# A change to a kernel

A Trainium2 kernel in Tile. Each change is traced through the code before it is run; then its result is given, and at the end why.

## The inputs

From the reference program:

~~~python
D_MODEL = 2048
BATCH = 1
SEQ = 256
DEPTH = 2
FOX_HEADS = 8
FOX_HEAD_DIM = 128
FOX_WIDTH = FOX_HEADS * FOX_HEAD_DIM
Q_BLOCK = 128
SSM_WIDTH = D_MODEL // 2
SSM_GROUP = 16
SSM_GROUPS = SSM_WIDTH // SSM_GROUP
SSM_STATE = 64
SWA_HEAD_DIM = 64
SWA_Q_HEADS = D_MODEL // SWA_HEAD_DIM
SWA_Q_PER_KV = 8
SWA_KV_HEADS = SWA_Q_HEADS // SWA_Q_PER_KV
WINDOW = 128
SWA_BLOCK = WINDOW
ROT_DIM = SWA_HEAD_DIM // 4
ROPE_THETA = 500000.0
D_FF = ((8 * D_MODEL + 3 * 256 - 1) // (3 * 256)) * 256
DEEPNORM_ALPHA = (2 * DEPTH) ** 0.25
DEEPNORM_BETA = (8 * DEPTH) ** -0.25
LN_EPS = 1e-5
N_EVEN = (DEPTH + 1) // 2
N_ODD = DEPTH // 2
EVEN_IN = 3 * FOX_WIDTH + FOX_HEADS + SSM_WIDTH
ODD_IN = (SWA_Q_HEADS + 2 * SWA_KV_HEADS) * SWA_HEAD_DIM
kernel_name = 'hybrid_fox_s5_swa_deepnorm_adaln'
~~~

The reference program's inputs, by name, type and shape:

~~~text
x: float32 [1, 256, 2048]
c: float32 [1, 2048]
positions: int32 [1, 256]
w_in_ab: float32 [1, 2048, 4104]
b_forget: float32 [1, 8]
ssm_lambda_re: float32 [1, 64, 64]
ssm_lambda_im: float32 [1, 64, 64]
ssm_log_dt: float32 [1, 64]
ssm_b_re: float32 [1, 64, 64, 16]
ssm_b_im: float32 [1, 64, 64, 16]
ssm_c_re: float32 [1, 64, 16, 64]
ssm_c_im: float32 [1, 64, 16, 64]
ssm_d: float32 [1, 64, 16]
w_glu: float32 [1, 1024, 1024]
b_glu: float32 [1, 1024]
w_out_ab: float32 [1, 2048, 2048]
w_in_c: float32 [1, 2048, 2560]
attn_sinks: float32 [1, 32]
w_out_c: float32 [1, 2048, 2048]
w_ada: float32 [2, 2048, 12288]
b_ada: float32 [2, 12288]
ln_mix_g: float32 [2, 2048]
ln_mix_b: float32 [2, 2048]
ln_ffn_g: float32 [2, 2048]
ln_ffn_b: float32 [2, 2048]
w_ffn_gate: float32 [2, 2048, 5632]
w_ffn_up: float32 [2, 2048, 5632]
w_ffn_down: float32 [2, 5632, 2048]
~~~

## The kernel

This version passes the check below. Parts that the changes do not touch are left out, as marked.

~~~python
import math
from collections import deque
from contextlib import ExitStack
import numpy as np
import concourse.bass as bass
import concourse.tile as tile
from concourse import mybir
F32 = mybir.dt.float32
F32R = mybir.dt.float32r
I32 = mybir.dt.int32
AF = mybir.ActivationFunctionType
ALU = mybir.AluOpType
PSUM = bass.MemoryType.PSUM
T = 256
D = 2048
KT = D // 128
ALPHA = 4.0 ** 0.25
EPS = 1e-5
NEG = -1.0e30
MAGIC = 12582912.0
TWO_PI_LO = 6.283185
SLOT = 2048
RING = 4
NSPLIT = 3
LOOK = NSPLIT - 1
UNIT = 8
AB_Q, AB_K, AB_V, AB_U = 0, 8, 16, 24
C_SEL = dict(ident=0, rot=128, foxm=256, swam=640, jrow=1024, m8=1088, m2=1096, invf=1098, sgn=1099)
C_WIDTH = 1100
V_BADA, V_LN, V_BGLU, V_D = 0, 192, 320, 328
V_WIDTH = 336
def _start_tiles():
    return [AB_U + i for i in range(8)] + [AB_K + i for i in range(4)]
def _k_outer(kts, ots):
    return [(k, o) for k in kts for o in ots]
def _o_outer(kts, ots):
    return [(k, o) for o in ots for k in kts]
# ... lines 38 to 68 left out
_ADA_AT = {
    "k2": [(0, 2)], "v": [(0, 2)], "q": [(0, 2)],
}
def _ada_plan(ph):
    groups = [
        (["k2", "v", "q", "glu", "o0"], [(0, 2), (0, 4), (0, 3)], 12),
        (["g00", "d00", "g01", "d01"], [(0, 5), (1, 1), (1, 0), (1, 2), (1, 4)], 24),
        (["c1", "cv", "c2", "o1"], [(1, 3)], 24),
        (["g10", "d10", "g11", "d11"], [(1, 5)], 190),
    ]
    return groups
def _pieces(tiles):
    return [tiles[i:i + 16] for i in range(0, len(tiles), 16)]
class Group:
    def __init__(self, ctx, phase, gi, tiles, mode, nslots, wide=False):
        self.ctx, self.phase, self.gi, self.mode = ctx, phase, gi, mode
        self.tiles = tiles
# ... lines 86 to 88 left out
        self.slot = {}
        for k, o in tiles:
            if o not in self.slot:
                self.slot[o] = len(self.slot)
        self.wide = wide
        self.banks = {}
        self.started = set()
    def bank(self, b):
        if b not in self.banks:
            self.banks[b] = self.ctx.acc()
        return self.banks[b]
class Ctx:
    def __init__(self, tc, I, out, es):
        self.tc, self.I, self.out = tc, I, out
        nc = self.nc = tc.nc
        self.const = es.enter_context(tc.tile_pool(name="const", bufs=1))
        self.ringp = es.enter_context(tc.tile_pool(name="ring", bufs=RING))
        self.wp = es.enter_context(tc.tile_pool(name="wp", bufs=NSPLIT))
        self.ar = es.enter_context(tc.tile_pool(name="ar", bufs=1))
        self.ps = es.enter_context(tc.tile_pool(name="ps", bufs=4, space=PSUM))
        self.px = es.enter_context(tc.tile_pool(name="px", bufs=1, space=PSUM))
        self.free_aux = deque(range(4))
        self.n = 0
        self.done = set()
        self.pending = deque()
        self.active = []
# ... lines 115 to 120 left out
    def name(self, s):
        self.n += 1
        return f"{s}_{self.n}"
    def slot(self, i, dtype=F32, s="sl"):
        return self.ar.tile([128, SLOT], dtype, tag=f"a{i}", name=self.name(s))
    def acc(self):
        return self.ps.tile([128, 512], F32, tag="acc", name=self.name("acc"))
    def aux_get(self):
        i = self.free_aux.popleft()
        return i, self.px.tile([128, 512], F32, tag=f"aux{i}", name=self.name("aux"))
    def aux_put(self, i):
        self.free_aux.append(i)
    def small(self, w, s, dtype=F32, p=128):
        return self.const.tile([p, w], dtype, name=self.name(s))
    def later(self, n, fn):
        self.due.append((self.clock + n, fn))
    def run_due(self, all_=False):
        while True:
            ready = [d for d in self.due if all_ or d[0] <= self.clock]
            if not ready:
                return
            self.due = [d for d in self.due if not (all_ or d[0] <= self.clock)]
            for _, fn in ready:
                fn()
    def job(self, name, gen, now=False):
        if now:
            self.active.append((name, gen))
        else:
            self.pending.append((name, gen))
    def bg(self):
        while self.pending and len(self.active) < self.max_active:
            self.active.append(self.pending.popleft())
        for e in list(self.active):
            try:
                next(e[1])
            except StopIteration:
                self.active.remove(e)
                self.done.add(e[0])
    def need(self, name):
        n = 0
        while name not in self.done:
            self.bg()
            n += 1
            assert n < 1000, name
    def add_piece(self, src, width):
        self.pieces.append((src, width))
        return len(self.pieces) - 1
    def dma_to(self, n):
        while self.issued <= min(n, len(self.pieces) - 1):
            src, width = self.pieces[self.issued]
            t = self.ringp.tile([128, 2048], F32, tag="w", name=self.name("w"))
            self.nc.sync.dma_start(t[:, :width], src)
            self.ptiles[self.issued] = t
            self.issued += 1
    def release_piece(self, i):
        del self.ptiles[i]
        self.dma_to(i + RING)
    def split(self, src, n):
        nc = self.nc
        wh = self.wp.tile([128, UNIT * 128], F32R, tag="wh", name=self.name("wh"))
        wl = self.wp.tile([128, UNIT * 128], F32R, tag="wl", name=self.name("wl"))
        nc.scalar.copy(wh[:, :n], src)
        nc.vector.tensor_sub(wl[:, :n], src, wh[:, :n].bitcast(F32))
        return wh, wl
def build(tc, I, out):
    nc = tc.nc
    V, A, PE, G = nc.vector, nc.scalar, nc.tensor, nc.gpsimd
    with ExitStack() as es:
        c = Ctx(tc, I, out, es)
        es.enter_context(tc.manual_schedule())
        cT = c.small(KT, "cT")
        nc.sync.dma_start(cT, I["cT"])
        vec = c.small(V_WIDTH, "vec")
        x_lo, x_hi = c.slot(4, s="x"), c.slot(5, s="x")
        xs = [x_lo.rearrange("p (t n) -> p t n", n=T), x_hi.rearrange("p (t n) -> p t n", n=T)]
        nc.scalar.dma_start(vec, I["vec"])
        nc.scalar.dma_start(x_lo, I["xT"][0])
        cst = c.small(C_WIDTH, "cst")
        nc.gpsimd.dma_start(cst, I["cst"])
        ident = cst[:, 0:128]
# ... lines 201 to 207 left out
        sgn = cst[:, 1099:1100]
        wf = c.small(KT * 8, "wf")
        nc.scalar.dma_start(wf, I["wf"])
        s5p = c.small(96, "s5p")
        nc.scalar.dma_start(s5p, I["s5p"])
        bfo = c.small(1, "bfo", p=8)
        nc.scalar.dma_start(bfo, I["bfo"])
        snk = c.small(32, "snk")
        nc.scalar.dma_start(snk, I["snk"])
        ones = c.small(128, "ones")
        V.memset(ones, 1.0)
        hpi = c.small(1, "hpi")
        V.memset(hpi, math.pi / 2)
        epst = c.small(1, "epst")
        V.memset(epst, EPS)
        cs = c.small(KT, "cs")
        A.activation(cs, cT, AF.Silu)
        bada = [vec[:, V_BADA + 96 * l:V_BADA + 96 * l + 96] for l in range(2)]
        for l in range(2):
            for s in (1, 4):
                V.tensor_scalar(bada[l][:, 16 * s:16 * s + 16], bada[l][:, 16 * s:16 * s + 16], 1.0, None, op0=ALU.add)
        mod = [c.small(96, f"mod{l}") for l in range(2)]
        def mvec(l, v):
            return mod[l][:, 16 * v:16 * v + 16]
        def lnv(l, kind, gb):
            o = V_LN + ((l * 2 + kind) * 2 + gb) * 16
            return vec[:, o:o + 16]
        bglu = vec[:, V_BGLU:V_BGLU + 8]
        dsk = vec[:, V_D:V_D + 8]
        snkn = c.small(32, "snkn")
        V.tensor_scalar(snkn, snk, -1.0, None, op0=ALU.mult)
        wfh = c.small(KT * 8, "wfh", F32R)
        wfl = c.small(KT * 8, "wfl", F32R)
        A.copy(wfh, wf)
        V.tensor_sub(wfl, wf, wfh.bitcast(F32))
        tiny = c.small(64, "tiny")
        lre, lim, ldt = s5p[:, 0:32], s5p[:, 32:64], s5p[:, 64:96]
        el = [c.slot(6 + i, s="el") for i in range(4)]
        elv = [t.rearrange("p (j s c m) -> p j s c m", j=2, s=4, c=2) for t in el]
        gcr, gci = c.slot(10, s="gcr"), c.slot(11, s="gci")
        gcv = [t.rearrange("p (t a h) -> p t a h", t=4, a=32) for t in (gcr, gci)]
        cosT, sinT = c.slot(12, s="cos"), c.slot(13, s="sin")
        et = c.slot(14, s="et")
        ms = c.slot(15, s="ms")
        ebd = c.slot(16, s="ebd")
        g4 = [ms[:, 1024:1536], ms[:, 1536:2048]]
        kc = ms[:, 0:512]
        d0 = ms[:, 512:1024]
        b_re, b_im = ms[:, 0:512], ms[:, 512:1024]
        m4 = c.small(32, "m4")
        ada01 = [c.const.tile([128, 512], F32, tag="ada", bufs=2, name=c.name("ada")) for i in range(2)]
        fl = c.small(256, "fl")
        def s5_load():
            nc.scalar.dma_start(ms[:, 0:1024], I["s5b"])
            nc.scalar.dma_start(gcr[:, 0:512], I["s5c"][0])
            nc.scalar.dma_start(gci[:, 0:512], I["s5c"][1])
        def a3(ap):
            return ap.rearrange("p (a h) -> p a h", h=16)
        def s5_params():
            reg = [s[:, o + 32 * i:o + 32 * i + 32] for s, o in ((ada01[0], 256), (ada01[1], 256), (fl, 0)) for i in range(8)]
            regi = iter(range(24))
            def new():
                return reg[next(regi)]
            t0, t1, t2, t3 = new(), new(), new(), new()
            ki = t3.bitcast(I32)
            def tt(o, a, b, op):
                V.tensor_tensor(o, a, b, op)
# ... lines 275 to 332 left out
            def cmul(orr, oi, ar_, ai, br, bi):
                tt(t0, ar_, br, ALU.mult)
                tt(t1, ai, bi, ALU.mult)
                tt(t2, ar_, bi, ALU.mult)
                tt(t3, ai, br, ALU.mult)
                tt(orr, t0, t1, ALU.subtract)
                tt(oi, t2, t3, ALU.add)
# ... lines 340 to 343 left out
            def bc(w):
                return w.rearrange("p (a o) -> p a o", o=1).to_broadcast([128, 32, 16])
# ... lines 346 to 373 left out
            for s in (0, 1, 2, 3):
# ... lines 375 to 391 left out
                for cc in range(2):
                    for jj in range(2):
                        b = c.px.tile([128, 512], F32, tag="aux3", name=c.name("tr"))
                        for j in range(4):
                            PE.transpose(b[:, 128 * j:128 * j + 128],
                                         ebd[:, 1024 * cc + 512 * jj + 128 * j:1024 * cc + 512 * jj + 128 * j + 128], ident)
                        for q in range(2):
                            A.copy(elv[2 * jj + q][:, :, s, cc, :],
                                   b[:, 256 * q:256 * q + 256].rearrange("p (j m) -> p j m", j=2))
                    yield
                if s == 3:
                    b = c.px.tile([128, 512], F32, tag="aux3", name=c.name("kc"))
# ... lines 404 to 413 left out
        def ada_front(info, t):
            l, v, blk, kg = info
            if kg == 0:
                accs[(l, v)] = c.const.tile([128, 512], F32, tag="ada", bufs=2, name=c.name("ada"))
# ... lines 418 to 425 left out
            if kg == 3:
                st = {}
                def mm():
                    if not c.free_aux:
                        c.later(1, mm)
                        return
                    st["i"], st["t"] = c.aux_get()
                    for j in range(4):
                        PE.matmul(st["t"][:, j:j + 1], lhsT=a[:, 128 * j:128 * j + 128], rhs=ones[:, 0:1],
                                  start=True, stop=True, skip_group_check=True)
                    c.later(1, fin)
                def fin():
                    o = 16 * v + 4 * blk
                    V.tensor_tensor(mod[l][:, o:o + 4], st["t"][:, 0:4], bada[l][:, o:o + 4], ALU.add)
                    c.aux_put(st["i"])
                    c.done.add(("ada", l, v, blk))
                c.later(2, mm)
        hh = [c.slot(0, F32R, "hh"), c.slot(1, F32R, "hh")]
        hl = [c.slot(2, F32R, "hl"), c.slot(3, F32R, "hl")]
        def hsel(pair, t):
            return pair[t // 8][:, 256 * (t % 8):256 * (t % 8) + 256]
        n_st = len(_start_tiles())
        for k in range(KT):
            c.add_piece(I["ada_s"][2 * k], 2048)
# ... lines 450 to 455 left out
        c.dma_to(RING - 1)
        c.free_aux = deque()
        ubank = [c.acc() for _ in range(4)]
        kbank = [c.px.tile([128, 512], F32, tag=f"aux{i}", name=c.name("kb")) for i in range(2)]
        abank = c.px.tile([128, 512], F32, tag="aux2", name=c.name("ab"))
        ada0 = [t[:, 0:256] for t in ada01]
        mod0 = c.small(32, "mod0")
        m0v = mod0.rearrange("p (t v) -> p t v", v=2)
        bad0 = c.small(32, "bad0")
        b0v = bad0.rearrange("p (t v) -> p t v", v=2)
        for v in range(2):
# ... lines 467 to 469 left out
        def s5_step():
            if next(s5job, 0) == 0 and False:
                pass
        def adv():
            try:
                next(s5job)
            except StopIteration:
                pass
        for st in range(KT + 1):
            if st < KT:
                k = st
                t = c.ptiles[3 * k]
                for v in range(2):
                    for kk in range(8):
                        PE.matmul(abank[:, 2 * k + v:2 * k + v + 1],
                                  lhsT=t[:, 256 * kk + 128 * v:256 * kk + 128 * v + 128],
                                  rhs=cs[:, kk:kk + 1], start=(k == 0 and v == 0 and kk == 0), stop=False,
                                  skip_group_check=True)
                c.release_piece(3 * k)
# ... lines 489 to 497 left out
            if st >= 1:
# ... lines 499 to 504 left out
                V.tensor_scalar(xt, xt, m0v[:, k, 1:2], m0v[:, k, 0:1], op0=ALU.mult, op1=ALU.add)
                A.copy(hsel(hh, k), xt)
                V.tensor_sub(hsel(hl, k), xt, hsel(hh, k).bitcast(F32))
                h_hi, h_lo = hsel(hh, k), hsel(hl, k)
# ... lines 509 to 511 left out
                for hf in range(2):
                    wh, wl = wsp[(k, hf)]
                    for i in range(n_st // 2):
                        s = hf * (n_st // 2) + i
                        bk = ubank[s // 2] if s < 8 else kbank[(s - 8) // 2]
                        o = bk[:, 256 * (s % 2):256 * (s % 2) + 256]
                        W = slice(128 * i, 128 * i + 128)
                        PE.matmul(o, lhsT=wh[:, W], rhs=h_hi, start=(k == 0 and s % 2 == 0), stop=False, skip_group_check=True)
                        PE.matmul(o, lhsT=wh[:, W], rhs=h_lo, start=False, stop=False, skip_group_check=True)
                        PE.matmul(o, lhsT=wl[:, W], rhs=h_hi, start=False, stop=(k == KT - 1), skip_group_check=True)
            if st < KT:
                k = st
                t = c.ptiles[3 * k + 2]
                hw = 128 * n_st // 2
                for hf in range(2):
                    wsp[(k, hf)] = c.split(t[:, hw * hf:hw * hf + hw], hw)
                c.release_piece(3 * k + 2)
                for _ in range(3):
                    adv()
        for _ in range(100):
            adv()
        c.done.add("s5a")
        u = c.slot(14, s="u")
        kT = c.slot(16, s="kT")
# ... lines 536 to 538 left out
        A.activation(ff, abank[0:8, 256:512], AF.Identity, bias=bfo)
        for i in range(4):
            A.copy(u[:, 512 * i:512 * i + 512], ubank[i])
        for i in range(2):
            V.tensor_copy(kT[:, 512 * i:512 * i + 512], kbank[i])
        c.free_aux = deque([3, 0, 1, 2])
        gt = c.slot(4, s="gt")
        gbv = gt[:, 0:1024].rearrange("p (c t a g h) -> p c t a g h", c=2, t=4, a=4, g=2)
        gbl = gt[:, 0:1024].rearrange("p (c t a m) -> p c t a m", c=2, t=4, a=4)
        xri = c.slot(5, s="xri")
        cos4, sin4 = (t.rearrange("p (j i n) -> p j i n", i=4, n=64) for t in (cosT, sinT))
        m4v = m4.rearrange("p (j i o) -> p j i o", i=4, o=1)
        S = {}
        def s5_run(hf):
            mul, add, sub = ALU.mult, ALU.add, ALU.subtract
            while len(c.free_aux) < 4:
                yield
            banks = [c.aux_get() for _ in range(4)]
            for jj in range(4):
                j = 4 * hf + jj
                for i in range(4):
                    rows = slice(32 * i, 32 * i + 32)
                    ur = u[rows, 256 * j:256 * j + 256].rearrange("p (n s) -> p s n", s=4)
                    wb = banks[i][1]
                    for cc in range(2):
                        o = 256 * cc + 64 * jj
                        for s in range(4):
                            PE.matmul(wb[:, o:o + 64], lhsT=elv[j // 2][rows, j % 2, s, cc, :], rhs=ur[:, s, :],
                                      start=(jj == 0 and cc == 0 and s == 0), stop=(s == 3), skip_group_check=True)
                yield
            def v3(ap):
                return ap.rearrange("p (j n) -> p j n", n=64)
            ta, tb, td, te = (gt[:, 1024 + 256 * n:1280 + 256 * n] for n in range(4))
            J = slice(4 * hf, 4 * hf + 4)
            for i in range(4):
                wre, wim = v3(banks[i][1][:, 0:256]), v3(banks[i][1][:, 256:512])
                co, sn = cos4[:, J, i, :], sin4[:, J, i, :]
                dd = d0[:, 256 * (i % 2):256 * (i % 2) + 256]
                A.copy(v3(dd), m4v[:, J, i, :].to_broadcast([128, 4, 64]))
                V.tensor_tensor(v3(ta), wre, co, mul)
                V.tensor_tensor(v3(tb), wim, sn, mul)
                V.tensor_tensor(ta, ta, tb, add)
                V.memset(v3(dd)[:, :, 0:1], 0.0)
                V.tensor_tensor(v3(tb), wim, co, mul)
                V.tensor_tensor(v3(td), wre, sn, mul)
                V.tensor_tensor(tb, tb, td, sub)
                c.aux_put(banks[i][0])
                yield
                V.tensor_tensor_scan(td, dd, ta, 0.0, op0=mul, op1=add)
                V.tensor_tensor_scan(te, dd, tb, 0.0, op0=mul, op1=add)
                xr, xi = xri[:, 256 * i:256 * i + 256], xri[:, 1024 + 256 * i:1280 + 256 * i]
                V.tensor_tensor(v3(ta), v3(td), co, mul)
                V.tensor_tensor(v3(tb), v3(te), sn, mul)
                V.tensor_tensor(xr, ta, tb, sub)
                V.tensor_tensor(v3(ta), v3(te), co, mul)
                V.tensor_tensor(v3(tb), v3(td), sn, mul)
                V.tensor_tensor(xi, ta, tb, add)
                yield
            yb = None
            for jj in range(4):
                j = 4 * hf + jj
                for cc in range(2):
                    for g in range(2):
                        A.activation(gbv[:, cc, 0:3, :, g, :], gcv[cc][:, 1:4, 4 * j:4 * j + 4, :], AF.Copy, scale=m2[:, g:g + 1])
                        A.activation(gbv[:, cc, 3, :, g, :], a3(g4[cc])[:, 4 * j:4 * j + 4, :], AF.Copy, scale=m2[:, g:g + 1])
                kt_ = cosT[:, 1024 * hf + 512 * (jj % 2):1024 * hf + 512 * (jj % 2) + 512]
                V.tensor_tensor(kt_.rearrange("p (t g h) -> p t g h", t=4, g=8),
                                kc[:, 64 * j:64 * j + 64].rearrange("p (t o h) -> p t o h", t=4, o=1).to_broadcast([128, 4, 8, 16]),
                                m8.rearrange("p (o g q) -> p o g q", o=1, q=1).to_broadcast([128, 4, 8, 16]), mul)
                yield
                if jj % 2 == 0:
                    while not c.free_aux:
                        yield
                    i3, yb = c.aux_get()
                yv = yb[:, 256 * (jj % 2):256 * (jj % 2) + 256].rearrange("p (n t) -> p n t", t=4)
                uj = u[:, 256 * j:256 * j + 256].rearrange("p (n t) -> p n t", t=4)
                for t in range(4):
                    PE.matmul(yv[:, :, t:4], lhsT=kt_[:, 128 * t:128 * t + 128], rhs=uj[:, :, 0:4 - t],
                              start=(jj % 2 == 0 and t == 0), stop=False, skip_group_check=True)
                for t in range(4):
                    for cc in range(2):
                        for i in range(4):
                            o = 1024 * cc + 256 * i + 64 * jj
                            PE.matmul(yv[32 * i:32 * i + 32, 1:64, t], lhsT=gbl[:, cc, t, i, :],
                                      rhs=xri[:, o:o + 63], start=False, stop=(cc == 1), skip_group_check=True,
                                      tile_position=(0, 32 * i))
                yield
                if jj % 2 == 1:
                    if j == 1:
                        S["s"] = c.slot(6, s="s")
                    for q in (j - 1, j):
                        sq = S["s"][:, 256 * q:256 * q + 256]
                        V.scalar_tensor_tensor(sq, u[:, 256 * q:256 * q + 256], dsk[:, q:q + 1],
                                               yb[:, 256 * (q % 2):256 * (q % 2) + 256], op0=mul, op1=add)
                    c.aux_put(i3)
                    sq = S["s"][:, 256 * (j - 1):256 * j + 256]
                    A.activation(sq, sq, AF.Gelu_apprx_tanh)
                    yield
            if hf == 1:
                S["sh"], S["sl"] = c.slot(7, F32R, "sh"), c.slot(8, F32R, "sl")
                for q in range(4):
                    W = slice(512 * q, 512 * q + 512)
                    A.copy(S["sh"][:, W], S["s"][:, W])
                    V.tensor_sub(S["sl"][:, W], S["s"][:, W], S["sh"][:, W].bitcast(F32))
                    yield
        for hf in range(2):
            c.job(("s5", hf), s5_run(hf))
        def forget_prep():
            fr = S["fr"] = c.slot(5, s="fr")
            V.memset(fr[0:64, :], 0.0)
            V.memset(fl[0:64, :], 0.0)
            z, e, m = ff, fr[64:72, 0:256], fr[64:72, 256:512]
            A.activation(e, z, AF.Abs)
            A.activation(e, e, AF.Exp, scale=-1.0)
            yield
            A.activation(e, e, AF.Ln, bias=1.0)
            V.tensor_scalar(m, z, 0.0, None, op0=ALU.min)
            V.tensor_sub(m, m, e)
            yield
            V.tensor_tensor_scan(e, ones[64:72, 0:1].to_broadcast([8, 256]), m, 0.0, op0=ALU.mult, op1=ALU.add)
            V.memset(fl[0:32, :], -1.0)
            V.tensor_copy(fl[32:40, :], e)
            f3 = fr.rearrange("p (h n) -> p h n", h=8)
            V.tensor_tensor(f3[0:8], e.rearrange("p (o n) -> p o n", o=1).to_broadcast([8, 8, 256]),
                            ident[64:72, 64:72].rearrange("p (h o) -> p h o", o=1).to_broadcast([8, 8, 256]), ALU.mult)
            A.copy(f3[32:40], ident[32:40, 32:40].rearrange("p (h o) -> p h o", o=1).to_broadcast([8, 8, 256]))
            yield
        stt_ = c.small(64, "st")
        def softmax_max(p, sp, mask, st, par, sink=None):
            V.tensor_tensor_reduce(p[:, 0:128], sp[:, 0:128], mask[:, 0:128], scale=1.0, scalar=-3.0e38,
                                   op0=ALU.add, op1=ALU.max, accum_out=st[:, 0:1])
            V.tensor_tensor_reduce(p[:, 128:384], sp[:, 128:384], mask[:, 128:384], scale=1.0, scalar=-3.0e38,
                                   op0=ALU.add, op1=ALU.max, accum_out=st[:, 1:2])
            if sink is None:
                V.tensor_scalar(st[:, 2:4], st[:, 0:2], -1.0, None, op0=ALU.mult)
            else:
                V.tensor_scalar(st[:, 2:4], st[:, 0:2], -1.0, snkn[:, sink:sink + 1], op0=ALU.mult, op1=ALU.min)
        def softmax_exp(p, st, sink=None):
            A.activation(p[:, 0:128], p[:, 0:128], AF.Exp, bias=st[:, 2:3], accum_out=st[:, 4:5])
            A.activation(p[:, 128:384], p[:, 128:384], AF.Exp, bias=st[:, 3:4], accum_out=st[:, 5:6])
            if sink is not None:
                A.activation(st[:, 6:8], st[:, 2:4], AF.Exp, bias=snk[:, sink:sink + 1])
        def softmax_norm(p, st, sink=None):
            if sink is not None:
                V.tensor_tensor(st[:, 4:6], st[:, 4:6], st[:, 6:8], ALU.add)
            V.reciprocal(st[:, 4:6], st[:, 4:6])
            V.tensor_scalar(p[:, 0:128], p[:, 0:128], st[:, 4:5], None, op0=ALU.mult)
            V.tensor_scalar(p[:, 128:384], p[:, 128:384], st[:, 5:6], None, op0=ALU.mult)
        def fox(hd):
            par = hd % 2
            buf = S["fox"]
            p = buf[:, 768 * par:768 * par + 384]
            pt = buf[:, 768 * par + 384:768 * par + 768]
            st = stt_[:, 8 * par:8 * par + 8]
            q = S["q"][:, 256 * hd:256 * hd + 256]
            k = kT[:, 256 * hd:256 * hd + 256]
            fr = S["fr"][0:64, 256 * hd:256 * hd + 256]
            while not c.free_aux:
                yield
            i1, sp = c.aux_get()
            PE.matmul(sp[:, 0:128], lhsT=q[:, 0:128], rhs=k[:, 0:128], start=True, stop=False, skip_group_check=True)
            PE.matmul(sp[:, 0:128], lhsT=fl[0:64, 0:128], rhs=fr[:, 0:128], start=False, stop=False, skip_group_check=True)
            PE.matmul(sp[:, 128:384], lhsT=q[:, 128:256], rhs=k, start=False, stop=False, skip_group_check=True)
            PE.matmul(sp[:, 128:384], lhsT=fl[0:64, 128:256], rhs=fr, start=False, stop=True, skip_group_check=True)
            yield
            softmax_max(p, sp, foxm, st, par)
            c.aux_put(i1)
            softmax_exp(p, st)
            yield
            softmax_norm(p, st)
            yield
            while not c.free_aux:
                yield
            i2, tp = c.aux_get()
            PE.transpose(tp[:, 0:128], p[:, 0:128], ident)
            PE.transpose(tp[:, 128:256], p[:, 128:256], ident)
            PE.transpose(tp[:, 256:384], p[:, 256:384], ident)
            yield
            A.copy(pt, tp[:, 0:384])
            c.aux_put(i2)
            yield
            while not c.free_aux:
                yield
            i3, op = c.aux_get()
            vt = S["v"]
            PE.matmul(op[:, 0:256], lhsT=vt[:, 128 * hd:128 * hd + 128], rhs=pt[:, 0:256], start=True, stop=False, skip_group_check=True)
            PE.matmul(op[:, 128:256], lhsT=vt[:, 1024 + 128 * hd:1024 + 128 * hd + 128], rhs=pt[:, 256:384], start=False, stop=True, skip_group_check=True)
            yield
            W = slice(256 * hd, 256 * hd + 256)
            A.copy(S["ah"][:, W], op[:, 0:256])
            V.tensor_sub(S["al"][:, W], op[:, 0:256], S["ah"][:, W].bitcast(F32))
            c.aux_put(i3)
        LNT = {}
        def ln_begin(l, kind, z, sl):
            la, lb = c.slot(sl[0], s="lna"), c.slot(sl[1], s="lnb")
            L = dict(z=z, l=l, kind=kind)
            for i, n in enumerate(["mu", "rs", "v", "t", "S1", "S2", "s", "S0"]):
                L[n] = la[:, 256 * i:256 * i + 256]
            L["ring"] = [lb[:, 256 * i:256 * i + 256] for i in range(8)]
            L["g"] = mvec(l, 2 if kind == 0 else 5)
            L["ab"] = c.const.tile([128, 64], F32, tag="lnab", bufs=2, name=c.name("lnab"))
            LNT["cur"] = L
            return L
        def zt(L, t):
            return L["z"][t // 8][:, 256 * (t % 8):256 * (t % 8) + 256]
        def z_evac(L, t, ps_, stats=True):
            V.scalar_tensor_tensor(zt(L, t), ps_, L["g"][:, t:t + 1], zt(L, t), op0=ALU.mult, op1=ALU.add)
            if not stats:
                return
            if t < 4:
# ... lines 749 to 757 left out
        def ln_stat(L, t):
            sq = L["ring"][t % 2]
            A.activation(sq, zt(L, t), AF.Square)
            if t == KT - 1:
                return
            if t == 0:
                V.tensor_copy(L["S1"], zt(L, 0))
                V.tensor_copy(L["S2"], sq)
            else:
                V.tensor_tensor(L["S1"], L["S1"], zt(L, t), ALU.add)
                V.tensor_tensor(L["S2"], L["S2"], sq, ALU.add)
        def ln_shift(L):
            while not c.free_aux:
                yield
            i, b = c.aux_get()
# ... lines 773 to 785 left out
        def ln_tail(L, nxt):
# ... lines 787 to 795 left out
            V.tensor_scalar(ab[:, 16:32], lb, ALPHA, None, op0=ALU.mult)
            if nxt is not None:
                nl, nv = nxt
                V.tensor_tensor(ab[:, 32:48], lg, mvec(nl, nv + 1), ALU.mult)
# ... lines 800 to 812 left out
        def ln_tile(L, t, hi, lo):
            ab = L["ab"]
            x = L["ring"][2 + t % 3]
            h = L["ring"][5 + t % 3]
            z = zt(L, t)
            V.tensor_tensor(x, z, L["mu"], ALU.subtract)
            V.tensor_tensor(x, x, L["rs"], ALU.mult)
            A.activation(hsel(hi, t), x, AF.Identity, scale=ab[:, 32 + t:33 + t], bias=ab[:, 48 + t:49 + t])
            A.activation(z, x, AF.Identity, scale=ab[:, t:t + 1], bias=ab[:, 16 + t:17 + t])
            V.tensor_scalar(h, x, ab[:, 32 + t:33 + t], ab[:, 48 + t:49 + t], op0=ALU.mult, op1=ALU.add)
            V.tensor_sub(hsel(lo, t), h, hsel(hi, t).bitcast(F32))
# ... lines 824 to 851 left out
        def rotate(src, dst, tmp):
            while not c.free_aux:
                yield
            i, b = c.aux_get()
            PE.matmul(b[:, 0:256], lhsT=rotm, rhs=src, start=True, stop=True)
            yield
            V.tensor_tensor(tmp, b[:, 0:256], W1["S"], ALU.mult)
            V.tensor_tensor(dst, src, W1["C"], ALU.mult)
            V.tensor_tensor(dst, dst, tmp, ALU.add)
            c.aux_put(i)
        def k_job(i):
            src = W1["qf"][:, 256 * (6 + i):256 * (7 + i)]
            yield from rotate(src, W1["k"][:, 256 * i:256 * i + 256], W1["m"][:, 1536:1792])
            yield
        def swa(t):
            par = t % 2
            qf = W1["qf"][:, 256 * (t % 6):256 * (t % 6) + 256]
            qr = W1["qr"][:, 512 * par:512 * par + 256]
            tm = W1["qr"][:, 512 * par + 256:512 * par + 512]
            buf = W1["pb"][par]
            yield from rotate(qf, qr, tm)
            yield
            pr = t // 8
            kk = W1["k"][:, 256 * pr:256 * pr + 256]
            sts = [stt_[:, 32 + 8 * (2 * par + h):40 + 8 * (2 * par + h)] for h in range(2)]
            ps_ = [buf[:, 768 * h:768 * h + 384] for h in range(2)]
            pts = [buf[:, 768 * h + 384:768 * h + 768] for h in range(2)]
            for h in range(2):
                while not c.free_aux:
                    yield
                i, sp = c.aux_get()
                R_ = slice(64 * h, 64 * h + 64)
                PE.matmul(sp[:, 0:128], lhsT=qr[R_, 0:128], rhs=kk[R_, 0:128], start=True, stop=False, skip_group_check=True)
                PE.matmul(sp[:, 128:384], lhsT=qr[R_, 128:256], rhs=kk[R_, :], start=False, stop=True, skip_group_check=True)
                yield
                softmax_max(ps_[h], sp, swam, sts[h], par, sink=2 * t + h)
# ... lines 888 to 893 left out
            for h in range(2):
                while not c.free_aux:
                    yield
                i, tp = c.aux_get()
# ... lines 898 to 900 left out
                yield
                A.copy(pts[h], tp[:, 0:384])
                c.aux_put(i)
            yield
            while not c.free_aux:
                yield
            i, op = c.aux_get()
            vt = W1["v"]
            for h in range(2):
                kvh = 2 * pr + h
                o = op[64 * h:64 * h + 64, 0:256]
                PE.matmul(o, lhsT=vt[:, 64 * kvh:64 * kvh + 64], rhs=pts[h][:, 0:256], start=True, stop=False, skip_group_check=True)
                PE.matmul(op[64 * h:64 * h + 64, 128:256], lhsT=vt[:, 256 + 64 * kvh:256 + 64 * kvh + 64], rhs=pts[h][:, 256:384], start=False, stop=True, skip_group_check=True)
            yield
            hi, lo = hsel(W1["ch"], t), hsel(W1["cl"], t)
            A.copy(hi, op[:, 0:256])
            V.tensor_sub(lo, op[:, 0:256], hi.bitcast(F32))
            c.aux_put(i)
        F = {}
        def evac_group(g):
            ph, gi = g.phase, g.gi
            if ph == "k2":
                for b in range(2):
                    A.copy(kT[:, 1024 + 512 * b:1536 + 512 * b], g.banks[b])
            elif ph == "v":
                vt = S["v"] = c.slot(9, s="v")
                for b in range(4):
                    (A.copy if b % 2 else V.tensor_copy)(vt[:, 512 * b:512 * b + 512], g.banks[b])
            elif ph == "q":
                if gi == 0:
                    c.need(("s5", 1))
                    S["q"] = c.slot(10, s="q")
                    S["ah"], S["al"] = c.slot(11, F32R, "ah"), c.slot(12, F32R, "al")
                    S["fox"] = c.slot(15, s="fox")
                    c.job("forget", forget_prep())
                    c.need("forget")
                for b in range(2):
                    A.activation(S["q"][:, 1024 * gi + 512 * b:1024 * gi + 512 * b + 512], g.banks[b], AF.Copy,
                                 scale=1.0 / math.sqrt(128.0))
                for hd in range(4 * gi, 4 * gi + 4):
                    c.job(("fox", hd), fox(hd))
            elif ph == "glu":
                S["oh"], S["ol"] = c.slot(13, F32R, "oh"), c.slot(4, F32R, "ol")
                hb = tiny
                for j in range(8):
                    W = slice(256 * j, 256 * j + 256)
                    src = g.banks[j // 2][:, 256 * (j % 2):256 * (j % 2) + 256]
                    tg = S["tg"][:, 256 * (j % 2):256 * (j % 2) + 256]
                    A.activation(tg, src, AF.Tanh, scale=0.5, bias=S["hb"][:, j:j + 1])
                    V.scalar_tensor_tensor(tg, tg, 1.0, S["s"][:, W], op0=ALU.add, op1=ALU.mult)
                    A.activation(S["oh"][:, W], tg, AF.Copy, scale=0.5)
                    V.scalar_tensor_tensor(S["ol"][:, W], tg, 0.5, S["oh"][:, W].bitcast(F32), op0=ALU.mult, op1=ALU.subtract)
                c.done.add("glu")
            elif ph == "c1":
                for j in range(4):
                    b = g.banks[j]
                    if j == 0:
                        A.copy(W1["qf"][:, 1536:2048], b)
                    else:
                        A.activation(W1["qf"][:, 512 * (j - 1):512 * j], b, AF.Copy, scale=0.125)
                c.job("k0", k_job(0))
                c.job("k1", k_job(1))
            elif ph == "cv":
                A.copy(W1["v"], g.banks[0])
                for t in range(6):
                    c.job(("swa", t), swa(t))
            elif ph == "c2":
                q0 = 6 + 4 * gi
                n = 4 if gi < 2 else 2
                for j in range(n // 2):
                    t = q0 + 2 * j
                    if t >= 6:
                        c.need(("swa", t - 6))
                        c.need(("swa", t - 5))
                    A.activation(W1["qf"][:, 256 * (t % 6):256 * (t % 6) + 512], g.banks[j], AF.Copy, scale=0.125)
                    c.job(("swa", t), swa(t))
                    c.job(("swa", t + 1), swa(t + 1))
            elif ph[0] == "g":
                for i, o in enumerate(sorted(x for x in g.slot if x < 44)):
# ... lines 980 to 985 left out
                    hi, lo = hsel(F["ah"], f), hsel(F["al"], f)
                    A.copy(hi, a)
                    V.tensor_sub(lo, a, hi.bitcast(F32))
        def evac_slot(g, o):
            L = LNT["cur"]
            s = g.slot[o]
            b = g.banks[s if g.wide else s // 2]
            src = b[:, 0:256] if g.wide else b[:, 256 * (s % 2):256 * (s % 2) + 256]
            z_evac(L, o, src, stats=not (g.phase[0] == "d" and g.phase[2] == "0"))
        def act_of(g, k):
            ph = g.phase
            if ph in ("k2", "v", "q", "c1", "cv", "c2") or ph[0] == "g" and ph != "glu":
                return hsel(hh_cur[0], k), hsel(hh_cur[1], k)
            if ph == "glu":
                return hsel([S["sh"]], k), hsel([S["sl"]], k)
            if ph == "o0":
                if k < 8:
                    c.need(("fox", k))
                    return hsel([S["ah"]], k), hsel([S["al"]], k)
                return hsel([S["oh"]], k - 8), hsel([S["ol"]], k - 8)
            if ph == "o1":
                c.need(("swa", k))
                return hsel(W1["ch"], k), hsel(W1["cl"], k)
            return hsel(F["ah"], k % 22), hsel(F["al"], k % 22)
        hh_cur = [hh, hl]
        def emit_unit(g, tiles, wh, wl):
            if g.mode == "B":
                for i, (k, o) in enumerate(tiles):
# ... lines 1014 to 1016 left out
                    b = g.bank(bi)
                    first = bi not in g.started
                    g.started.add(bi)
                    g.left[o] -= 1
                    dst = b[:, 256 * half:256 * half + 256]
                    W = slice(128 * i, 128 * i + 128)
                    PE.matmul(dst, lhsT=wh[:, W], rhs=hi, start=first, stop=False, skip_group_check=True)
                    PE.matmul(dst, lhsT=wh[:, W], rhs=lo, start=False, stop=False, skip_group_check=True)
                    PE.matmul(dst, lhsT=wl[:, W], rhs=hi, start=False, stop=(g.left[o] == 0), skip_group_check=True)
                    if g.left[o] == 0 and (g.phase in ("o0", "o1") or g.phase[0] == "d"):
                        c.later(1, lambda o=o: evac_slot(g, o))
            else:
                n_o = len(g.slot)
                w = min(512, 128 * n_o)
                for k in sorted({k for k, _ in tiles}):
# ... lines 1032 to 1034 left out
                    for tt in range(2):
                        X = slice(128 * tt, 128 * tt + 128)
                        for act, ww in ((hi, wh), (hi, wl), (lo, wh)):
                            for j in range(128 * n_o // w):
                                if n_o == 8:
                                    dst, bi = g.bank(2 * tt + j)[:, :], 2 * tt + j
                                else:
                                    dst, bi = g.bank(0)[:, 256 * tt:256 * tt + 256], 0
                                first = bi not in g.started
                                g.started.add(bi)
                                c0 = 128 * i0 + w * j
                                PE.matmul(dst, lhsT=act[:, X], rhs=ww[:, c0:c0 + w], start=first,
                                          stop=(last and act is lo), skip_group_check=True)
                for k, o in tiles:
                    g.left[o] -= 1
            if not (g.phase in ("o0", "o1") or g.phase[0] == "d") and all(v == 0 for v in g.left.values()):
                c.later(1, lambda: evac_group(g))
        def flush():
            c.run_due(all_=True)
        def ada_ready(l, v):
            for blk in range(4):
                n = 0
                while ("ada", l, v, blk) not in c.done:
                    flush()
                    n += 1
                    assert n < 10, (l, v, blk)
        def start_ln(l, kind, nxt, dst):
            flush()
            L = LNT["cur"]
            for v in nxt_vecs(nxt):
                ada_ready(*v)
            assert not c.active and not c.pending, (c.active, c.pending)
            ln_tail(L, nxt)
            hi = [c.slot(2, F32R, "hh"), c.slot(4, F32R, "hh")]
# ... lines 1069 to 1071 left out
            def upto(n):
                while state["t"] < min(n, KT):
                    ln_tile(L, state["t"], hi, lo)
                    state["t"] += 1
            return upto
        def nxt_vecs(nxt):
            return [] if nxt is None else [(nxt[0], nxt[1]), (nxt[0], nxt[1] + 1)]
        hooks = {}
        def hook_o0():
# ... lines 1081 to 1086 left out
            L = ln_begin(0, 0, xr, (14, 3))
            def scale():
                for t in range(KT):
                    A.activation(zt(L, t), zt(L, t), AF.Copy, scale=ALPHA)
                    if t % 4 == 3:
                        yield
            F["scale"] = scale
        def hook_glu():
            flush()
            c.need(("s5", 1))
            S["hb"] = c.small(8, "hb")
            V.tensor_scalar(S["hb"], bglu, 0.5, None, op0=ALU.mult)
            S["tg"] = c.slot(14, s="tg")[:, 0:512]
        def hook_ffn(l):
            upto = start_ln(l, 0, (l, 3), None)
            c.upto = upto
            F["tmp"] = c.slot(13, s="ftmp")
            F["ah"] = [c.slot(i, F32R, "fah") for i in (7, 8, 9)]
            F["al"] = [c.slot(i, F32R, "fal") for i in (10, 11, 12)]
        def hook_d0(l):
            flush()
            ada_ready(l, 5)
            ln_begin(l, 1, F["z"], (14, 16))
        def hook_c1():
            c.upto = start_ln(0, 1, (1, 0), None)
            W1["ch"], W1["cl"] = [c.slot(i, F32R, "ch") for i in (7, 8)], [c.slot(i, F32R, "cl") for i in (9, 10)]
            W1["qf"] = c.slot(12, s="qf")
            W1["qr"] = c.slot(0 + 13, s="qr")[:, 0:1024]
            W1["kt"] = None
            W1["pb"] = [c.slot(3, s="pb"), c.slot(15, s="pb")]
# ... lines 1117 to 1145 left out
        def front_to(nw):
            while fw[0] < nw and fp[0] < len(items):
                front_one()
        def front_one():
            it = items[fp[0]]
            t = c.ptiles[it["piece"]]
            if it["kind"] == "w":
                n = 128 * len(it["tiles"])
                split_of[it["wi"]] = c.split(t[:, it["c0"]:it["c0"] + n], n)
                fw[0] += 1
            else:
                ada_front(it["info"], t)
            if it["last"]:
                c.release_piece(it["piece"])
            fp[0] += 1
        witems = [it for it in items if it["kind"] == "w"]
        for it in witems:
# ... lines 1163 to 1169 left out
            c.run_due()
            if ph == "o0" and it["group"].gi == 0 and "o0r" not in c.done and it["group"].left[min(it["group"].slot)] <= 8:
                c.done.add("o0r")
                for hd in range(8):
                    c.need(("fox", hd))
                c.need("scale")
                ada_ready(0, 2)
            kmax = max(k for k, _ in it["tiles"])
# ... lines 1178 to 1181 left out
            c.bg()
            if ph == "c1" and "rope" not in c.done and kmax == 2:
                c.job("rope", rope_prep())
        flush()
        L = LNT["cur"]
# ... lines 1187 to 1197 left out
def make_items(c, I):
# ... lines 1199 to 1202 left out
    for name, groups in ph:
        lst = []
        tiles_all = []
        for gi, (arr, tiles) in enumerate(groups):
            mode = "A" if name in ("v", "cv") else "B"
            wide = bool((name in ("o0", "o1") or (name[0] == "d" and name[2] == "1")) and gi == len(groups) - 1)
            g = Group(c, name, gi, tiles, mode, None, wide)
            assert len(tiles) % UNIT == 0
            for i in range(0, len(tiles), UNIT):
                lst.append(dict(kind="w", group=g, tiles=tiles[i:i + UNIT], arr=arr))
        assert len(lst) % 2 == 0
        seq[name] = lst
    items = []
    ada = {}
    for phases, vecs, tail in _ada_plan(ph):
        names = [n for n in phases]
        units = [(n, i) for n in names for i in range(0, len(seq[n]), 2)]
        pcs = [(l, v, blk, kg) for l, v in vecs for blk in range(4) for kg in range(4)]
        avail = max(1, len(units) - tail // 2)
# ... lines 1222 to 1270 left out
def _q_order():
    order = []
    for t in range(16):
        b = 16 * (t // 8) + t % 8
        order += [b, b + 8]
    return order
def _pack(w4, tiles, per=16):
    ks = np.array([k for k, _ in tiles])
    os_ = np.array([o for _, o in tiles])
    a = w4[ks, :, os_, :]
    n = len(tiles) // per
    return np.ascontiguousarray(a.reshape(n, per, 128, 128).transpose(0, 2, 1, 3)).reshape(n, 128, per * 128)
def _layout(x, c, positions, w_in_ab, b_forget, ssm_lambda_re, ssm_lambda_im, ssm_log_dt, ssm_b_re, ssm_b_im,
            ssm_c_re, ssm_c_im, ssm_d, w_glu, b_glu, w_out_ab, w_in_c, attn_sinks, w_out_c, w_ada, b_ada,
            ln_mix_g, ln_mix_b, ln_ffn_g, ln_ffn_b, w_ffn_gate, w_ffn_up, w_ffn_down):
    def col(v):
        return v.reshape(-1, 128).T
    def t4(w):
        return w.reshape(w.shape[0] // 128, 128, w.shape[1] // 128, 128)
    I = {}
# ... lines 1291 to 1300 left out
    def gp(a):
        return a.reshape(32, 2, 64).transpose(1, 2, 0).reshape(128, 32)
    dt = np.broadcast_to(ssm_log_dt[0][:, None], (64, 64))
    I["s5p"] = np.ascontiguousarray(np.concatenate([gp(ssm_lambda_re[0]), gp(ssm_lambda_im[0]), gp(dt)], axis=1))
    def bp(a):
        return a.reshape(32, 2, 64, 16).transpose(1, 2, 0, 3).reshape(128, 512)
# ... lines 1307 to 1327 left out
    tiles = {}
# ... lines 1329 to 1334 left out
def kernel(**inputs):
# ... lines 1336 to 1339 left out
    I = {}
    for name, a in arrays.items():
        I[name] = nc.dram_tensor(f"in_{name}", a.shape, mybir.dt.from_np(a.dtype), kind="ExternalInput").ap()
    out = nc.dram_tensor("out_0", (4, 128, 1024), F32, kind="ExternalOutput").ap()
# ... lines 1344 to 1349 left out
~~~

## The check

Each version is built for the chip and then run in the instruction-level simulator with its race detector on. The run must end, and the outputs must be finite and agree with the reference within bounds. A version can fail by a data race, a semaphore race, a deadlock, NaN or inf, wrong values, a read of memory that it has not written, or a refusal by the build. The simulator fills memory that was never written with NaN and refuses most reads of bytes that still belong to an earlier tile. Tile gives a tile its slot at its first write; tiles of one tag take their slots in the order in which the code first writes them, while other ready work may be reordered; a deadlock over slots is found when the kernel is built. The race detector takes semaphore waits and drains, with what follows from them, as order. Queue order serves between TensorE's matmuls and transposes, except in the row-tile case below; on another engine it does not order a compute instruction's write after an earlier compute instruction's read, whatever the distance. It also counts as data races, when nothing orders them, two engines on one PSUM bank and 32-partition quadrant, reads included; two matmuls from different row tiles of one tiling mode into one bank and quadrant; and two Pool instructions in which different Q7 cores both read or both write the same 16 partitions, the cores being counted from each operand's start partition. A wait on an engine's compute instruction covers its earlier compute instructions. Most reads of SBUF or PSUM bytes last written under another tensor's name are refused, padding included.

## Change 1, to the kernel above

~~~diff
--- before.py
+++ after.py
@@ -240,7 +240,6 @@
         wfl = c.small(KT * 8, "wfl", F32R)
         A.copy(wfh, wf)
         V.tensor_sub(wfl, wf, wfh.bitcast(F32))
-        tiny = c.small(64, "tiny")
         lre, lim, ldt = s5p[:, 0:32], s5p[:, 32:64], s5p[:, 64:96]
         el = [c.slot(6 + i, s="el") for i in range(4)]
         elv = [t.rearrange("p (j s c m) -> p j s c m", j=2, s=4, c=2) for t in el]
@@ -551,7 +550,7 @@
         S = {}
         def s5_run(hf):
             mul, add, sub = ALU.mult, ALU.add, ALU.subtract
-            while len(c.free_aux) < 4:
+            while len(c.free_aux) < 4 or hf and ("s5", 0) not in c.done:
                 yield
             banks = [c.aux_get() for _ in range(4)]
             for jj in range(4):
@@ -565,7 +564,8 @@
                         for s in range(4):
                             PE.matmul(wb[:, o:o + 64], lhsT=elv[j // 2][rows, j % 2, s, cc, :], rhs=ur[:, s, :],
                                       start=(jj == 0 and cc == 0 and s == 0), stop=(s == 3), skip_group_check=True)
-                yield
+                if jj % 2:
+                    yield
             def v3(ap):
                 return ap.rearrange("p (j n) -> p j n", n=64)
             ta, tb, td, te = (gt[:, 1024 + 256 * n:1280 + 256 * n] for n in range(4))
@@ -594,6 +594,12 @@
                 V.tensor_tensor(v3(tb), v3(td), sn, mul)
                 V.tensor_tensor(xi, ta, tb, add)
                 yield
+            if hf:
+                S["sh"], S["sl"] = c.slot(9, F32R, "sh"), c.slot(8, F32R, "sl")
+            def parts(q):
+                W = slice(512 * q, 512 * q + 512)
+                A.copy(S["sh"][:, W], S["s"][:, W])
+                V.tensor_sub(S["sl"][:, W], S["s"][:, W], S["sh"][:, W].bitcast(F32))
             yb = None
             for jj in range(4):
                 j = 4 * hf + jj
@@ -605,6 +611,9 @@
                 V.tensor_tensor(kt_.rearrange("p (t g h) -> p t g h", t=4, g=8),
                                 kc[:, 64 * j:64 * j + 64].rearrange("p (t o h) -> p t o h", t=4, o=1).to_broadcast([128, 4, 8, 16]),
                                 m8.rearrange("p (o g q) -> p o g q", o=1, q=1).to_broadcast([128, 4, 8, 16]), mul)
+                if hf:
+                    if jj != 2:
+                        parts((0, 1, 0, 2)[jj])
                 yield
                 if jj % 2 == 0:
                     while not c.free_aux:
@@ -622,8 +631,8 @@
                             PE.matmul(yv[32 * i:32 * i + 32, 1:64, t], lhsT=gbl[:, cc, t, i, :],
                                       rhs=xri[:, o:o + 63], start=False, stop=(cc == 1), skip_group_check=True,
                                       tile_position=(0, 32 * i))
-                yield
                 if jj % 2 == 1:
+                    yield
                     if j == 1:
                         S["s"] = c.slot(6, s="s")
                     for q in (j - 1, j):
@@ -633,14 +642,9 @@
                     c.aux_put(i3)
                     sq = S["s"][:, 256 * (j - 1):256 * j + 256]
                     A.activation(sq, sq, AF.Gelu_apprx_tanh)
-                    yield
-            if hf == 1:
-                S["sh"], S["sl"] = c.slot(7, F32R, "sh"), c.slot(8, F32R, "sl")
-                for q in range(4):
-                    W = slice(512 * q, 512 * q + 512)
-                    A.copy(S["sh"][:, W], S["s"][:, W])
-                    V.tensor_sub(S["sl"][:, W], S["s"][:, W], S["sh"][:, W].bitcast(F32))
-                    yield
+            if hf:
+                yield
+                parts(3)
         for hf in range(2):
             c.job(("s5", hf), s5_run(hf))
         def forget_prep():
@@ -690,6 +694,8 @@
             p = buf[:, 768 * par:768 * par + 384]
             pt = buf[:, 768 * par + 384:768 * par + 768]
             st = stt_[:, 8 * par:8 * par + 8]
+            while hd >= 2 and ("fox", hd - 2) not in c.done:
+                yield
             q = S["q"][:, 256 * hd:256 * hd + 256]
             k = kT[:, 256 * hd:256 * hd + 256]
             fr = S["fr"][0:64, 256 * hd:256 * hd + 256]
@@ -869,6 +875,8 @@
             qr = W1["qr"][:, 512 * par:512 * par + 256]
             tm = W1["qr"][:, 512 * par + 256:512 * par + 512]
             buf = W1["pb"][par]
+            while t >= 2 and ("swa", t - 2) not in c.done:
+                yield
             yield from rotate(qf, qr, tm)
             yield
             pr = t // 8
@@ -923,7 +931,7 @@
                 for b in range(2):
                     A.copy(kT[:, 1024 + 512 * b:1536 + 512 * b], g.banks[b])
             elif ph == "v":
-                vt = S["v"] = c.slot(9, s="v")
+                vt = S["v"] = c.slot(7, s="v")
                 for b in range(4):
                     (A.copy if b % 2 else V.tensor_copy)(vt[:, 512 * b:512 * b + 512], g.banks[b])
             elif ph == "q":
@@ -941,7 +949,6 @@
                     c.job(("fox", hd), fox(hd))
             elif ph == "glu":
                 S["oh"], S["ol"] = c.slot(13, F32R, "oh"), c.slot(4, F32R, "ol")
-                hb = tiny
                 for j in range(8):
                     W = slice(256 * j, 256 * j + 256)
                     src = g.banks[j // 2][:, 256 * (j % 2):256 * (j % 2) + 256]
~~~

### Trace

1. Hunks in order.
 - `tiny` (const pool, 64 columns) is dropped.
 - `s5_run`: the start guard also waits for `("s5", 0)` when `hf` is 1.
 - The input-matmul loop yields only after odd `jj`.
 - For `hf` 1, `S["sh"]` (now tag a9, formerly a7) and `S["sl"]` (a8) are created before the output loop. A helper `parts(q)` does one quarter of the split.
 - `parts((0, 1, 0, 2)[jj])` is called for `jj` 0, 1, 3.
 - The yield after the output matmuls remains for odd `jj` only.
 - The yield after the Gelu and the old split block go. `hf` 1 ends with a yield and `parts(3)`.
 - `fox` and `swa` wait for the job two before.
 - `S["v"]` moves from a9 to a7.
 - `hb = tiny` is dropped.

2. `tiny`. The printed reader is `hb = tiny`, and that `hb` is never used: the Tanh takes `bias=S["hb"][:, j:j + 1]`, a separate tile from `hook_glu`. Both printed mentions leave together. Parts of `s5_params` are left out, so an unseen use cannot be checked. On the printed lines nothing reads the name any more.

3. Guard of `s5_run`. It parses as `len(c.free_aux) < 4 or (hf and ("s5", 0) not in c.done)`. The name matches `c.job(("s5", hf), s5_run(hf))`, and `bg` adds `e[0]` to `done` on StopIteration. Job 0 is queued first and its `hf` of 0 makes the second term false, so it never waits for itself. Whatever `max_active` is, job 0 sits at the front of `pending`. The guard also separates the halves in their shared `xri`, `gt` and `d0`. Nothing is circular here.

4. Can the guard starve job 1 inside `need`, which calls `bg` but not `run_due`? An ada `mm` holding one aux bank would stay unresolved there, and job 1 needs four at its start. Count the trips. Job 0 now yields 2 (input) + 8 (four `i`, two each) + 4 + 2 (output) = 16 times, so it ends on its 17th `next`; previously there were 4 + 8 + 8 + 2 = 22 yields. The first `need(("s5", 1))` is in the evacuation of `q` group 0. `k2` has 4 × 16 = 64 tiles, or 8 units; `v` has 128, or 16 units; `q` group 0 adds 8 when its four heads are 64 tiles. That makes about 32 calls of `bg` before the `need`. Job 1 may start near the 18th, leaving about fifteen tries, and an ada `mm` holds its bank for one clock (`c.later(1, fin)`). The exact ada spacing is in left-out lines of `make_items`. After the start only `while not c.free_aux` can block, and that needs one of four banks. The margin is wide, though not proven to the unit.

5. Fewer yields in the input loop. For `jj` 0 and 1 the matmuls are now emitted together. Bank `banks[i]` receives only rows `32*i` onward, so within the job each bank sees one row tile. The `start` flag is still only on `jj == 0 and cc == 0 and s == 0`; later columns find clear bits and overwrite, as the Trainium skill's PSUM page describes for disjoint columns after a single `first_mm`. Column sets `256*cc + 64*jj` are disjoint. Emission density alone changes.

6. Output loop without the even yield. After `jj` 0 the next trip rewrites `gbv` and the other half of `kt_`. `gbv` was read by the matmuls of `jj` 0 through `gbl`; they are emitted earlier, so the write is tracked against them on the same tile `gt`. `kt_` alternates through `512 * (jj % 2)`, and at `jj` 2 it returns to a half whose readers are already emitted. Job 0 writes `cosT` columns 0 to 1023, while job 1 reads `cos4[:, 4:8]`, columns 1024 to 2047; job 1 overwrites those only after its own rotations. `yb` is held from `jj` even to odd, so one bank spans the pair as before.

7. Does `parts` read finished data? `S["s"]` quarter `q` holds `j` = 2q and 2q+1.
 - Job 1, `jj` 0: `parts(0)` covers `j` 0 and 1, put through Gelu at job 0's `jj` 1.
 - `jj` 1: `parts(1)` covers `j` 2 and 3, done at job 0's `jj` 3. Job 0 is complete by the guard.
 - `jj` 2: skipped; the tuple's second 0 is unused.
 - `jj` 3: `parts(2)` covers `j` 4 and 5, with Gelu emitted at job 1's `jj` 1.
 - After the loop: `parts(3)` covers `j` 6 and 7, with Gelu emitted at `jj` 3.
 Each quarter is written once, after its Gelu. The Gelu and the copy are both on ScalarE and the subtraction is on VectorE; the waits come from tile dependences on `S["s"]`. The operands are the old block's own: an F32R copy, then a subtraction of the bitcast. All of it is SBUF.

8. Tag a9. `el[3]` is read through `elv[j // 2]` for `j` 6 and 7, that is job 1's `jj` 2 and 3. `S["sh"]` is created after that loop and first written at `parts(0)`, later still. Tag a8: `el[2]` serves `j` 4 and 5, also earlier. The first writes therefore wait on TensorE instructions already issued ahead of them, with no back edge. Is a9 wanted by another while `sh` lives? The old owner `v` has left it. The next printed user is `hook_ffn`'s `(7, 8, 9)`, after the glu matmuls.

9. Tag a7. `el[1]` serves `j` 2 and 3, job 0's `jj` 2 and 3, emitted by its second `next`. `v` is first written when phase `v` evacuates, after about 24 units. Would a late job 0 leave `el[1]` reads after that write, closing a slot cycle? Job 0 needs four free banks once; `c.free_aux = deque([3, 0, 1, 2])` supplies them at the outset, and ada holds one only briefly. The old placement waited for job 1's reads of `el[3]`, so the demand has become looser.

10. Life of `v` in a7. `fox` reads `S["v"]` up to head 7. In `o0`, all eight are needed before the evacuation, and `start_ln` asserts that no job is active or pending before `hook_ffn` takes slot 7. `hook_o0` is partly left out, so the slots of `xr` are unseen. `hook_d0` passes `F["z"]` to `ln_begin` while `F["ah"]` holds 7 to 9; a residual living there would clash with the feed-forward tiles. No printed line takes a7 in the window.

11. `fox` guard. `p`, `pt` and `st` alternate with `hd % 2`; head `hd` now waits for `("fox", hd - 2)`, the key used in `c.job`. The older job stands ahead of it in the FIFO, active or done, so the wait ends. Heads 0 and 1 pass through. Its views taken before the wait are slices of `buf` and `stt_`, without access.

12. `swa` guard. The same form. `c2` calls `c.need(("swa", t - 6))` before `qf` is overwritten; each predecessor was queued earlier, so the chain 0, 2, 4 and 1, 3, 5 resolves. `qr` and `pb` are picked by `par`, which agrees with the distance of two. Deferred reads of `qf` still precede its rewrite through that `need`.

13. `glu` consumers. `act_of` takes `S["sh"]` and `S["sl"]`. `hook_glu` runs `c.need(("s5", 1))`, which now ends after `parts(3)`, so all 2048 columns are written under those names.

14. Weighing. The riskiest new access is the write of `v` into a7, closed by job 0's input matmuls coming within its first two advances while `v` evacuates some 24 units on. Next is the start of job 1 under `need`, with about fifteen spare tries. Data order, tag order and operand forms close on printed lines. The forecast is that the version passes.

Verdict before the run: it passes the check (chance of passing: 86 in 100).

### Result

The version passed the check.

## Why change 1 passed

A near version deadlocked:

~~~text
DeadlockException: Deadlock detected!
Tile v_298_2988 (needed by I-2990, InstTensorCopy from kernel.py::931) is waiting for a slot of tag 'a9' of pool 'ar' (bufs=1); all of that tag's slots are held by el_22_115.
Tile acc_299_2993 (needed by I-2994, InstMatmult from kernel.py::1025) is waiting for a slot of tag 'acc' of pool 'ps' (bufs=4); all of that tag's slots are held by acc_232_2343, acc_233_2345, acc_234_2351, acc_235_2353.
Tile w_303_3055 (needed by I-3056, InstDMACopy from kernel.py::172) is waiting for a slot of tag 'w' of pool 'ring' (bufs=4); all of that tag's slots are held by w_284_2868, w_285_2874, w_294_2932, w_295_2982.
[cut]
~~~

From that version to this one (the hunks that bear on the fault; 3 others are left out):

~~~diff
--- before.py
+++ after.py
@@ -594,4 +595,10 @@
                 V.tensor_tensor(xi, ta, tb, add)
                 yield
+            if hf:
+                S["sh"], S["sl"] = c.slot(9, F32R, "sh"), c.slot(8, F32R, "sl")
+            def parts(q):
+                W = slice(512 * q, 512 * q + 512)
+                A.copy(S["sh"][:, W], S["s"][:, W])
+                V.tensor_sub(S["sl"][:, W], S["s"][:, W], S["sh"][:, W].bitcast(F32))
             yb = None
             for jj in range(4):
@@ -633,12 +643,7 @@
                     sq = S["s"][:, 256 * (j - 1):256 * j + 256]
                     A.activation(sq, sq, AF.Gelu_apprx_tanh)
-                    yield
-            if hf == 1:
-                S["sh"], S["sl"] = c.slot(7, F32R, "sh"), c.slot(8, F32R, "sl")
-                for q in range(4):
-                    W = slice(512 * q, 512 * q + 512)
-                    A.copy(S["sh"][:, W], S["s"][:, W])
-                    V.tensor_sub(S["sl"][:, W], S["s"][:, W], S["sh"][:, W].bitcast(F32))
-                    yield
+            if hf:
+                yield
+                parts(3)
         for hf in range(2):
             c.job(("s5", hf), s5_run(hf))
@@ -927,5 +932,5 @@
                     A.copy(kT[:, 1024 + 512 * b:1536 + 512 * b], g.banks[b])
             elif ph == "v":
-                vt = S["v"] = c.slot(9, s="v")
+                vt = S["v"] = c.slot(7, s="v")
                 for b in range(4):
                     (A.copy if b % 2 else V.tensor_copy)(vt[:, 512 * b:512 * b + 512], g.banks[b])
~~~

The easiest place to break was the slot that `v` takes. The guard `or hf and ("s5", 0) not in c.done`, which the near version also has, puts job 1's input matmuls after job 0. Those with `elv[j // 2]` at `j` 6 and 7 are the last readers of `el[3]`, which lives in tag `a9`.

In the near version `vt = S["v"] = c.slot(9, s="v")` was issued before those reads. The message shows it: `v_298_2988` waits for `a9`, held by `el_22_115`. `I-2994`, an `InstMatmult`, waits for an `acc` bank; the four holders are likely `v`'s own banks, which the stuck copies should empty. TensorE's later work, job 1's reads of `el[3]` likely included, stands behind it, so the slot is never freed.

Now `c.slot(7, s="v")` replaces `el[1]`, last read at `j` 2 and 3. Job 0 emits both by its second `next`, some 22 units before `v` is evacuated, which comes after 8 + 16 = 24. `S["sh"]` takes `a9` after job 1's input loop, and its first write, `parts(0)`, follows every read of `el[3]`. The old `c.slot(7, F32R, "sh")` is gone, so `a7` is free for `v`.

Rule, from code and message: with one buffer per tag, a first write needs the former tile's last reader issued where it can still run.

On a chip. No chip run of this version is shown, and a pass in the simulator leaves that open.

The trace in hindsight. The forecast was right. Step 9 decided it: it asked whether a late reader of `el[1]` could close a slot cycle and answered with job 0's second `next`; step 8 closed the matching question for `S["sh"]` in `a9`. Recounted: 2 + 8 + 4 + 2 = 16 yields, so job 0 ends on the 17th `next`; formerly 22; 8 + 16 + 8 = 32 units to the evacuation of `q` group 0. The pass settles the doubt of step 4 about starved aux banks, that of step 2 about `tiny` in left-out lines, and that of step 10 about `a7` and `F["z"]`. Steps 2, 4 and 10 rested partly on left-out lines.

To carry over. When a guard delays a job in a kernel with single-buffer tags, list which old tiles that job still reads, and check that no tile issued before those reads takes one of their tags.
